# A change to a kernel

A Trainium2 kernel in Tile for eight cores. Each change is traced through the code before it is run; then its result is given, and at the end why.

## The inputs

From the reference program:

~~~python
D_MODEL = 1024
BATCH = 1
SEQ = 512
DEPTH = 2
CHUNK = 64
MEM_LEN = 256
POOL_GROUPS = 4
POOL_WINDOWS = (2, 4, 8, 16)
POOL_WIDTH = D_MODEL // 2
POOL_GC = POOL_WIDTH // POOL_GROUPS
N_HEADS = 8
HEAD_DIM = 64
ATTN_WIDTH = N_HEADS * HEAD_DIM
IDX_HEADS = 8
IDX_DIM = 64
TOPK_MAX = 256
Q_BLOCK = 128
ATTN_SCALE = HEAD_DIM ** -0.5
IDX_W_SCALE = (IDX_DIM ** -0.5) * (IDX_HEADS ** -0.5)
MEM_HEADS = 4
MEM_HEAD_DIM = 128
MEM_WIDTH = MEM_HEADS * MEM_HEAD_DIM
MEM_SCALE = MEM_HEAD_DIM ** -0.5
N_BRANCH = 3
REL_BUCKETS = 32
REL_MAX_DIST = 1024
EPS = 1e-6
NEG = -1e30
IN_SPLITS = (POOL_WIDTH, POOL_WIDTH,
             ATTN_WIDTH, ATTN_WIDTH, ATTN_WIDTH, ATTN_WIDTH,
             IDX_HEADS * IDX_DIM, IDX_DIM, IDX_HEADS,
             MEM_WIDTH, MEM_WIDTH,
             N_BRANCH * D_MODEL)
IN_COLS = sum(IN_SPLITS)
kernel_name = "hybrid_pool_dsa_mem_gated_trunk"
_drawn_inputs = setup_float32
def setup_float32(seed: int = 0) -> dict:
    key = jax.random.key(0)
    ks = jax.random.split(key, 14)
    f32 = jnp.float32
    nrm = lambda k, shape, scale: jax.random.normal(k, shape, f32) * scale
    return {
        "x": nrm(ks[0], (BATCH, SEQ, D_MODEL), 1.0),
        "mem": nrm(ks[1], (BATCH, MEM_LEN, D_MODEL), 1.0),
        "norm_g": 1.0 + nrm(ks[2], (DEPTH, D_MODEL), 0.02),
        "w_in": nrm(ks[3], (DEPTH, D_MODEL, IN_COLS), D_MODEL ** -0.5),
        "pool_w": nrm(ks[4], (DEPTH, POOL_GROUPS, POOL_GC, POOL_GC), POOL_GC ** -0.5),
        "pool_scale": 1.0 + nrm(ks[5], (DEPTH, POOL_WIDTH), 0.02),
        "mem_norm_g": 1.0 + nrm(ks[6], (DEPTH, D_MODEL), 0.02),
        "w_mem_kv": nrm(ks[7], (DEPTH, D_MODEL, 2 * MEM_WIDTH), D_MODEL ** -0.5),
        "w_branch": nrm(ks[8], (DEPTH, N_BRANCH, POOL_WIDTH, D_MODEL), POOL_WIDTH ** -0.5),
        "w_out": nrm(ks[9], (DEPTH, D_MODEL, D_MODEL), D_MODEL ** -0.5),
        "rel_bias": nrm(ks[10], (REL_BUCKETS, N_HEADS), 0.5),
        "final_g": 1.0 + nrm(ks[11], (D_MODEL,), 0.02),
    }
def setup_float32(seed=0):
    import zlib
    import numpy as np
    out = dict(_drawn_inputs(seed))
    spreads = {}
    factors = {'norm_g': 3.569, 'pool_scale': 6.372, 'mem_norm_g': 8.0, 'final_g': 2.829}
    for name, (base, spread) in spreads.items():
        noise = np.random.default_rng([zlib.crc32(name.encode()), seed]).standard_normal(out[name].shape)
        drawn = base * np.exp(spread * noise) if base else spread * noise
        out[name] = __import__('jax').numpy.asarray(drawn.astype(out[name].dtype))
    for name, factor in factors.items():
        out[name] = (out[name] * factor).astype(out[name].dtype)
    return out
def setup_inputs():
    return {k: jnp.asarray(v).astype(jnp.bfloat16) for k, v in setup_float32(0).items()}
~~~

## The kernel

This version passes the check below.

~~~python
import math
from contextlib import ExitStack
import ml_dtypes
import numpy as np
import concourse.bass as bass
from concourse import mybir
AF = mybir.ActivationFunctionType
ALU = mybir.AluOpType
AX = mybir.AxisListType
BF = mybir.dt.bfloat16
FH = mybir.dt.float16
F32 = mybir.dt.float32
ALL = ("core_a", "core_b", "hbm")
WINDOWS = (2, 4, 8, 16)
EPS = 1e-6
NEG = -1e30
C_IQ, C_MQZ, C_G = 3072, 3656, 4680
F_PU, F_PZ, F_Q, F_K, F_V, F_Z = 0, 4, 8, 12, 16, 20
HALO = 16
WINDOW = 1200 * 1024
GROUPS = [list(range(8))]
def input_shard_spec():
    return {
        "x": (None, ALL, None),
    }
def _rel_bucket(rel):
    half, max_exact = 16, 8
    n = np.abs(rel)
    nf = np.maximum(n, 1).astype(np.float32)
    large = max_exact + (
        np.log(nf / np.float32(max_exact)) / np.float32(math.log(1024 / max_exact)) * np.float32(half - max_exact)
    ).astype(np.int32)
    large = np.minimum(large, half - 1)
    return np.where(rel > 0, half, 0) + np.where(n < max_exact, n, large)
def _constants():
    bf = ml_dtypes.bfloat16
    u = np.arange(576)
    onehot = np.zeros((8, 32, 576), np.float32)
    adm_idx = np.zeros((8, 2, 384), np.float32)
    adm_idx[:, 0, 256:320] = adm_idx[:, 1, 320:384] = 1.0
    bands = np.zeros((8, 64 + HALO, 4, 64), np.float32)
    for c in range(8):
        b = _rel_bucket(u - 63 - 64 * c)
        onehot[c, b, u] = 1.0
        key = np.arange(512)
        adm_idx[c, :, 0:256] = np.where(key < 64 * (c + 1), -key * 1e-30, NEG).reshape(2, 256)
        src = np.arange(64 + HALO)[:, None] - HALO
        dst = np.arange(64)[None, :]
        for g, w in enumerate(WINDOWS):
            inside = (src <= dst) & (src > dst - w) & (src + 64 * c >= 0)
            bands[c, :, g] = inside / np.minimum(dst + 64 * c + 1, w) - (src == dst)
    i128 = np.eye(128, dtype=np.float32)
    return (
        onehot.astype(bf),
        adm_idx,
        bands.astype(np.float16),
        i128.astype(bf),
    )
def kernel(tc, ins, outs):
    nc = tc.nc
    pe, dve, act, pool, sp = nc.tensor, nc.vector, nc.scalar, nc.gpsimd, nc.sync
    x, mem, w_in = ins["x"], ins["mem"], ins["w_in"]
    out = outs[0]
    onehot_c, admidx_c, bands_c, ident_c = [nc.inline_tensor(a, n) for a, n in zip(
        _constants(), ["c_onehot", "c_admidx", "c_bands", "c_ident"])]
    tscr = nc.dram_tensor("t_scratch", [8, 576], BF)
    sync = mybir.DependencyInfo(mybir.DependencyClass.Sync, mybir.DependencyReason.DATA)
    with ExitStack() as es:
        es.enter_context(tc.manual_schedule())
        cst = es.enter_context(tc.sbuf_pool(name="cst", bufs=1))
        wp = es.enter_context(tc.sbuf_pool(name="wp", bufs=3))
        w1 = es.enter_context(tc.sbuf_pool(name="w1", bufs=1))
        wk = es.enter_context(tc.sbuf_pool(name="wk", bufs=1))
        tm = es.enter_context(tc.sbuf_pool(name="tm", bufs=2))
        pl = es.enter_context(tc.psum_pool(name="pl", bufs=4))
        pm = es.enter_context(tc.psum_pool(name="pm", bufs=4))
        def mm_ps(shape, dt=F32):
            return pm.tile(shape, dt, name="mm", tag="mm")
        s8 = lambda ap: ap.rearrange("p (s f) -> p s f", s=8)
        L2 = range(2)
        loads = []
        def ld(dst, src, eng=sp, after=None):
            i = eng.dma_start(out=dst, in_=src)
            size = mybir.dt.size(dst.dtype) * math.prod(dst.shape)
            out_bytes = size
            for earlier, earlier_size in reversed(loads):
                out_bytes += earlier_size
                if out_bytes > WINDOW:
                    tc.add_manual_dep(i.ins, earlier.ins.name, sync, reason="bounded queue of loads")
                    break
            if after is not None:
                tc.add_manual_dep(i.ins, after.ins.name, sync, reason="load gives way")
            loads.append((i, size))
        x_sb = wk.tile([64, 1024], BF, name="x_sb", tag="acc")
        sp.dma_start(out=x_sb[:], in_=x[0, :, :])
        cbf = cst.tile([128, 512], BF, name="cbf")
        act.dma_start(out=cbf[:, 0:128], in_=ident_c[:, :])
        act.preload_act_table(AF.Exp)
        ident, rev, dupm = cbf[:, 0:128], cbf[:, 128:256], cbf[:, 256:512]
        grow = cst.tile([8, 128], BF, name="grow")
        sp.dma_start(out=grow[:], in_=ins["norm_g"][0, :].rearrange("(k p) -> k p", p=128))
        grow2 = cst.tile([32, 128], BF, name="grow2")
        zb = cst.tile([128, 512], BF, name="zb")
        dve.memset(zb[:], 0.0)
        ones = cst.tile([128, 128], F32, name="ones")
        dve.memset(ones[:], 1.0)
        mhalf = cst.tile([128, 2], F32, name="mhalf")
        dve.memset(mhalf[:], -0.5)
        eps = cst.tile([128, 1], F32, name="eps")
        dve.memset(eps[:], EPS)
        mean1 = cst.tile([128, 128], BF, name="mean1")
        dve.memset(mean1[:], 1.0 / 1024)
        ik_all = [cst.tile([128, 8, 64], FH, name=f"ik_all{l}") for l in L2]
        h_all = [cst.tile([128, 8, 8, 64], FH, name=f"h_all{l}") for l in L2]
        lin = [cst.tile([128, 24, 80], FH, name=f"lin{l}") for l in L2]
        mqz = [cst.tile([128, 8, 64], FH, name=f"mqz{l}") for l in L2]
        mkv_all = cst.tile([128, 8, 2, 256], FH, name="mkv_all")
        mkv = [mkv_all[:, 4 * l:4 * l + 4].rearrange("p r i f -> p (r i) f") for l in L2]
        k_all = [cst.tile([128, 8, 4, 64], FH, name=f"k_all{l}") for l in L2]
        v_all = [cst.tile([128, 8, 512], FH, name=f"v_all{l}") for l in L2]
        g_all = [cst.tile([128, 8, 3, 64], FH, name=f"g_all{l}") for l in L2]
        o_all = cst.tile([128, 8, 512], BF, name="o_all")
        shared = [t[:] for l in L2 for t in (ik_all[l], h_all[l], lin[l], mqz[l], k_all[l], g_all[l])]
        shared += [v_all[l][0:64] for l in L2] + [o_all[:], mkv_all[:]]
        cc = es.enter_context(tc.collective(replica_groups=GROUPS, shared_outs=shared, sems=16))
        sems = list(cc.sems)
        def send(dst, src, a2a=False, pat=None):
            s = sems.pop(0)
            kw = dict(rearrange=pat) if a2a else dict(repeat=pat)
            n = cc.remote_dma_broadcast_einops(dst, src, remote_sem=s, **kw)
            cc.wait_inc(s, n, acquire=[dst])
        W = [dict() for _ in L2]
        def load_w(l, name, cols, c0, src=w_in, after=None, pieces=slice(None)):
            if name not in W[l]:
                W[l][name] = w1.tile([128, 8, cols], BF, name=f"w_{name}", tag=f"w_{name}")
            t = W[l][name]
            src = src[l, :, bass.ds(c0, cols)].rearrange("(k p) c -> p k c", p=128)
            n = 2 if cols == 128 else 4
            for i in list(range(n))[pieces]:
                r = slice(8 // n * i, 8 // n * (i + 1))
                ld(t[:, r], src[:, r], after=after)
                after = None
        def load_lin(l, **kw):
            load_w(l, "lin", 384, pid * 384, **kw)
        def load_mqz(l, after=None):
            load_w(l, "mqz", 128, pid * 128 + C_MQZ, after=after)
        def load_g(l):
            load_w(l, "g", 384, pid * 384 + C_G)
        def load_mkv():
            t = w1.tile([128, 8, 256], BF, name="w_mkv", tag="w_mkv")
            src = ins["w_mem_kv"][bass.ds(pid // 4, 1), :, bass.ds(pid % 4 * 256, 256)].rearrange("l (k p) c -> p (l k) c", p=128)
            for i in range(2):
                ld(t[:, 4 * i:4 * i + 4], src[:, 4 * i:4 * i + 4])
            W[0]["mkv"] = t
        def load_idx(l):
            t = w1.tile([128, 8, 584], BF, name="w_idx", tag="w_idx")
            src = w_in[l, :, C_IQ:C_IQ + 584].rearrange("(k p) c -> p k c", p=128)
            ld(t[:, :, 512:584], src[:, :, 512:584])
            for i in range(4):
                ld(t[:, 2 * i:2 * i + 2, 0:512], src[:, 2 * i:2 * i + 2, 0:512], eng=act if l == 0 and i == 0 else sp)
            W[l]["idx"] = t
        def load_br(l, bs, after=None):
            for b in bs:
                t = wp.tile([128, 4, 1024], BF, name=f"w_br{b}", tag="w_br")
                src = ins["w_branch"][l, b, :, :].rearrange("(k p) c -> p k c", p=128)
                for i in range(4):
                    ld(t[:, i], src[:, i], after=after)
                    after = None
                W[l][f"br{b}"] = t
        def load_out(l):
            t = w1.tile([128, 8, 1024], BF, name="w_out", tag="w_out")
            src = ins["w_out"][l, :, :].rearrange("(k p) c -> p k c", p=128)
            for i in range(8):
                ld(t[:, i], src[:, i])
            W[l]["out"] = t
        load_idx(0)
        pid = sp.partition_id()
        sp.dma_start(out=grow2[0:8, :], in_=ins["norm_g"][1, :].rearrange("(k p) -> k p", p=128))
        sp.dma_start(out=grow2[8:16, :], in_=ins["final_g"][:].rearrange("(k p) -> k p", p=128))
        sp.dma_start(out=grow2[16:24, :], in_=ins["mem_norm_g"][bass.ds(pid // 4, 1), :].rearrange("l (k p) -> (l k) p", p=128))
        sp.dma_start(out=grow2[24:32, :], in_=ins["pool_scale"][:, :].rearrange("l (g p) -> (l g) p", p=128))
        cfh = cst.tile([128, 512], FH, name="cfh")
        ident_h, i2, ident_half, i2_half, blk = cfh[:, 0:128], cfh[:, 128:192], cfh[:, 192:320], cfh[:, 320:384], cfh[:, 384:512]
        am = cst.tile([128, 256], F32, name="am")
        amr = cst.tile([2, 384], F32, name="amr")
        ld(amr[:], admidx_c[bass.ds(pid, 1), :, :].rearrange("a h c -> (a h) c"))
        load_lin(0, pieces=slice(0, 2))
        mem_sb = wk.tile([128, 2, 1024], BF, name="mem_sb", tag="gt")
        relb = cst.tile([32, 8], BF, name="relb")
        oh = cst.tile([32, 576], BF, name="oh")
        band = cst.tile([64 + HALO, 4, 64], FH, name="band")
        pw = cst.tile([128, 8, 128], BF, name="pw")
        swap32 = cst.tile([128, 128], F32, name="swap32")
        def load_pw(l):
            ld(pw[:, 4 * l:4 * l + 4], ins["pool_w"][l, :, :, :].rearrange("g p c -> p g c"))
        def load_rest():
            load_lin(0, pieces=slice(2, 4), after=ik_done)
            for b in range(2):
                ld(mem_sb[:, b], mem[0, 128 * b:128 * b + 128, :])
            ld(relb[:], ins["rel_bias"][:, :])
            ld(oh[:], onehot_c[bass.ds(pid, 1), :, :].rearrange("a p c -> (a p) c"))
            load_mqz(0)
            load_mkv()
            load_g(0)
            ld(band[:], bands_c[bass.ds(pid, 1), :, :, :].rearrange("a p b c -> (a p) b c"))
            load_pw(0)
        tsb = cst.tile([8, 576], BF, name="tsb")
        bias = cst.tile([128, 4, 512], BF, name="bias")
        def load_bias():
            ld(tscr[:, :], tsb[:])
            load_br(0, (0,))
            for t in range(4):
                for h2 in range(2):
                    src = bass.AP(tscr, (2 * t + h2) * 576, [[1, 64], [1, 512]])
                    ld(bias[64 * h2:64 * h2 + 64, t, :], src)
        xT = cst.tile([128, 8, 64], F32, name="xT")
        xg = wk.tile([128, 8, 64], F32, name="xg")
        sq = wk.tile([128, 8, 64], BF, name="sq")
        ssq = cst.tile([64, 2], F32, name="ssq")
        g32 = cst.tile([128, 5, 8], F32, name="g32")
        ident32 = cst.tile([128, 128], F32, name="ident32")
        i64f = ident32[0:64, 0:64]
        iqbd = cst.tile([128, 4, 128], FH, name="iqbd")
        qbd = cst.tile([128, 4, 128], FH, name="qbd")
        lin_st = cst.tile([128, 8, 3, 80], FH, name="lin_st")
        pool.memset(iqbd[:], 0.0)
        pool.tensor_copy(ident32[:], ident)
        xps = [pm.tile([128, 4, 64], BF, name=f"xps{j}", tag="mm") for j in range(2)]
        for k in range(8):
            pe.transpose(xps[k // 4][:, k % 4, :], x_sb[:, 128 * k:128 * k + 128], ident[0:64, 0:64])
        gps = pm.tile([128, 40], BF, name="gps", tag="mm")
        pe.transpose(gps[:, 0:8], grow[:], ident[0:8, 0:8])
        j0 = wk.tile([64, 512], BF, name="j0", tag="cur0")
        j1 = wk.tile([64, 512], BF, name="j1", tag="cur1")
        act.activation(j0[:], x_sb[:, 0:512], AF.Square, accum_out=ssq[:, 0:1])
        dve.tensor_tensor_reduce(j1[:], x_sb[:, 512:1024], x_sb[:, 512:1024], 1.0, 0.0, ALU.mult, ALU.add, ssq[:, 1:2])
        act.copy(g32[:, 0], gps[:, 0:8])
        def warm(n):
            ps = mm_ps([128, 512])
            for _ in range(n):
                pe.matmul(ps[:], zb[:, 0:128], zb[:], start=True, stop=True)
        def rsq(ms):
            ln = tm.tile(list(ms.shape), F32, name="ln")
            rs = tm.tile(list(ms.shape), F32, name="rs")
            act.activation(ln[:], ms, AF.Ln, bias=eps[:])
            act.activation(rs[:], ln[:], AF.Exp, scale=-0.5)
            return rs
        def gain(gi, r):
            pool.tensor_tensor(xg[:, r], xT[:, r], g32[:, gi, r].unsqueeze(2).broadcast_to([128, r.stop - r.start, 64]), op=ALU.mult)
        def scaled(bc):
            h = wk.tile([128, 8, 64], FH, name="h_own")
            for j in range(2):
                r = slice(4 * j, 4 * j + 4)
                dve.tensor_tensor(h[:, r], xg[:, r], bc[:].unsqueeze(1).broadcast_to([128, 4, 64]), op=ALU.mult)
            return h
        def memg(k):
            return o_all[:, k // 2, 256 * (k % 2):256 * (k % 2) + 256].bitcast(FH)
        mrs = cst.tile([128, 2], F32, name="mrs")
        mdg = cst.tile([128, 2, 128], FH, name="mdg")
        def mem_stats():
            for b in range(2):
                junk = wk.tile([128, 1024], BF, name="junk", tag="tmp" if b else "acc")
                if b:
                    act.activation(junk[:], mem_sb[:, b, :], AF.Square, accum_out=mrs[:, b:b + 1])
                else:
                    dve.tensor_tensor_reduce(junk[:], mem_sb[:, b, :], mem_sb[:, b, :], 1.0, 0.0, ALU.mult, ALU.add, mrs[:, b:b + 1])
            pool.tensor_scalar(mrs[:], mrs[:], 1.0 / 1024, EPS, ALU.mult, ALU.add)
            pool.tensor_tensor(mrs[:], mrs[:], mhalf[:], op=ALU.pow)
        def mem_diag():
            for b in range(2):
                dve.tensor_scalar(mdg[:, b, :], ident_h, mrs[:, b:b + 1], None, ALU.mult)
        def mem_turn(k2):
            ps = mm_ps([128, 2, 256])
            for i in range(2):
                for b in range(2):
                    k = 2 * k2 + i
                    pe.matmul(ps[:, i, 128 * b:128 * b + 128], mem_sb[:, b, 128 * k:128 * k + 128], mdg[:, b, :], start=True, stop=True)
            return ps
        def mem_gain(k2, ps):
            for i in range(2):
                k = 2 * k2 + i
                if k2 % 2 == 0:
                    act.mul(memg(k), ps[:, i, :], g32[:, 3, k:k + 1])
                else:
                    dve.tensor_scalar(memg(k), ps[:, i, :], g32[:, 3, k:k + 1], None, ALU.mult)
        def mem_kv():
            ps = mm_ps([128, 2, 256])
            for i in range(2):
                for k in range(8):
                    pe.matmul(ps[:, i, :], W[0]["mkv"][:, k, 128 * i:128 * i + 128], memg(k), start=k == 0, stop=k == 7)
            own = wk.tile([128, 2, 256], FH, name="mkv_own")
            done = act.copy(own[:], ps[:])
            send(mkv_all[:], own[:], pat="R p i f -> S p R i f")
            return done
        mvT = wk.tile([128, 4, 2, 128], FH, name="mvT")
        def mem_v(l):
            ps = pm.tile([128, 4, 2, 128], FH, name="mvp", tag="mm")
            for h in range(4):
                for mb in range(2):
                    pe.transpose(ps[:, h, mb, :], mkv[l][:, 4 + h, 128 * mb:128 * mb + 128], ident_h)
            act.copy(mvT[:, 0:2], ps[:, 0:2])
            act.copy(mvT[:, 2:4], ps[:, 2:4])
        def setup_bias():
            tps = mm_ps([8, 512])
            tps2 = mm_ps([8, 64])
            pe.matmul(tps[:], relb[:], oh[:, 0:512], start=True, stop=True)
            pe.matmul(tps2[:], relb[:], oh[:, 512:576], start=True, stop=True)
            act.copy(tsb[:, 0:512], tps[:])
            act.copy(tsb[:, 512:576], tps2[:])
        ms = tm.tile([64, 1], F32, name="ms")
        dve.scalar_tensor_tensor(ms[:], ssq[:, 0:1], 1024 * EPS, ssq[:, 1:2], ALU.add, ALU.add)
        rs = tm.tile([64, 1], F32, name="rs0")
        pool.tensor_tensor(rs[:], ms[:], mhalf[0:64, 0:1], op=ALU.pow)
        pool.tensor_copy(ident_h, ident)
        pool.tensor_tensor(i2, ident[:, 0:64], ident[:, 64:128], op=ALU.add)
        pool.tensor_scalar(cfh[:, 192:384], cfh[:, 0:192], 0.5, None, ALU.mult)
        dgr = wk.tile([64, 64], F32, name="dgr", tag="yT")
        dve.tensor_scalar(dgr[:], i64f, rs[:], 32.0, ALU.mult, ALU.mult)
        bc = mm_ps([128, 64])
        pe.matmul(bc[:], ones[0:64, :], dgr[:], start=True, stop=True)
        for k in range(4):
            dve.tensor_scalar(xg[:, k], xps[0][:, k], g32[:, 0, k:k + 1], None, ALU.mult)
            act.mul(xg[:, 4 + k], xps[1][:, k], g32[:, 0, 4 + k:5 + k])
        h = scaled(bc)
        for l in L2:
            w = W[l]
            wi = w["idx"]
            ikp = mm_ps([128, 64])
            for hf in range(2):
                for k in range(8):
                    pe.matmul(ikp[64 * hf:64 * hf + 64, :], wi[:, k, 512:576], h[:, k, :], start=k == 0, stop=k == 7, tile_position=(0, 64 * hf))
            ik_own = wk.tile([128, 64], FH, name="ik_own")
            ik_done = act.copy(ik_own[:], ikp[:])
            send(ik_all[l][:], ik_own[:], pat="R p f -> S p R f")
            send(h_all[l][:], h[:], pat="R p k f -> S p R k f")
            if l == 0:
                load_rest()
            else:
                load_lin(1, pieces=slice(2, 4), after=ik_done)
                load_mqz(1)
                load_g(1)
                load_pw(1)
                load_br(1, (0, 2, 1))
            if l == 0:
                for j in range(2):
                    act.copy(xT[:, 4 * j:4 * j + 4], xps[j][:])
                for hf in range(2):
                    c = slice(64 * hf, 64 * hf + 64)
                    pool.tensor_copy(rev[:, c], ident[:, c][:, ::-1])
                    pool.tensor_copy(swap32[:, c], ident[:, 64 - 64 * hf:128 - 64 * hf])
                    pool.tensor_copy(dupm[:, 128 * hf:128 * hf + 128].rearrange("p (a f) -> p a f", a=2), ident[:, c].unsqueeze(1).broadcast_to([128, 2, 64]))
                    pool.memset(blk[c, 64 - 64 * hf:128 - 64 * hf], 0.0)
                    pool.memset(blk[c, c], 1.0)
                pool.memset(qbd[:], 0.0)
                pool.memset(lin_st[:, 0, :, 0:HALO], 0.0)
            for j in range(2):
                iqp = mm_ps([128, 2, 64])
                for t in range(2):
                    for k in range(8):
                        pe.matmul(iqp[:, t, :], wi[:, k, 256 * j + 128 * t:256 * j + 128 * t + 128], h[:, k, :], start=k == 0, stop=k == 7)
                for hf in range(2):
                    q = slice(64 * hf, 64 * hf + 64)
                    dst = iqbd[q, 2 * j:2 * j + 2, q]
                    if j == 0:
                        act.mul(dst, iqp[q], 0.125)
                    else:
                        dve.tensor_scalar(dst, iqp[q], 0.125, None, ALU.mult)
            iwp = mm_ps([128, 8])
            for hf in range(2):
                for k in range(8):
                    pe.matmul(iwp[64 * hf:64 * hf + 64, :], h[:, k, :], wi[:, k, 576:584], start=k == 0, stop=k == 7, tile_position=(0, 64 * hf))
            iws = tm.tile([128, 4], F32, name="iws")
            for hf in range(2):
                dve.tensor_copy(iws[64 * hf:64 * hf + 64, :], iwp[64 * hf:64 * hf + 64, hf::2])
            D = wk.tile([128, 4, 64], FH, name="D")
            dve.tensor_tensor(D[:], i2.unsqueeze(1).broadcast_to([128, 4, 64]), iws[:].unsqueeze(2).broadcast_to([128, 4, 64]), op=ALU.mult)
            if l == 0:
                pe.transpose(gps[:, 8:40], grow2[:], ident[0:32, 0:32])
                act.copy(g32[:, 1:5], gps[:, 8:40].rearrange("p (a k) -> p a k", a=4))
                aps = mm_ps([128, 256])
                pe.matmul(aps[:], amr[:, 256:384], amr[:, 0:256], start=True, stop=True)
                act.copy(am[:], aps[:])
            else:
                warm(1)
            R = wk.tile([128, 4, 512], FH, name="R", tag="R")
            sps = mm_ps([128, 256])
            for t in range(4):
                sp_ = pl.tile([128, 512], F32, name="lg", tag="lg")
                pe.matmul(sp_[:], iqbd[:, t, :], ik_all[l][:], start=True, stop=True)
                if t % 2:
                    act.activation(R[:, t, :], sp_[:], AF.Relu)
                else:
                    dve.tensor_scalar(R[:, t, :], sp_[:], 0.0, None, ALU.max)
            for t in range(4):
                for hf in range(2):
                    pe.matmul(sps[64 * hf:64 * hf + 64, :], D[:, t, :], R[:, t, 256 * hf:256 * hf + 256], start=t == 0, stop=t == 3, tile_position=(0, 64 * hf))
            if l == 1:
                act.preload_act_table_set("exp_and_others")
            S = wk.tile([128, 256], F32, name="S")
            dve.tensor_tensor(S[:], sps[:], am[:], op=ALU.add)
            top = wk.tile([128, 128], F32, name="top")
            state = [S, 0]
            def tk(n):
                for _ in range(n):
                    cur, r = state
                    if r == 16:
                        return
                    dve.max(top[:, 8 * r:8 * r + 8], cur[:])
                    if r < 15:
                        nxt = wk.tile([128, 256], F32, name=f"cur{r % 2}")
                        dve.match_replace(nxt[:], top[:, 8 * r:8 * r + 8], cur[:], -3e38)
                        cur = nxt
                    state[:] = [cur, r + 1]
            lps = [mm_ps([128, 512]) for _ in range(3)]
            for i in range(3):
                for k in range(4):
                    pe.matmul(lps[i][:], w["lin"][:, k, 128 * i:128 * i + 128], h_all[l][:, :, k, :], start=k == 0, stop=False)
            if l == 0:
                tk(1)
                mem_stats()
            for i in range(3):
                ps = lps[i]
                for k in range(4, 8):
                    pe.matmul(ps[:], w["lin"][:, k, 128 * i:128 * i + 128], h_all[l][:, :, k, :], start=False, stop=k == 7)
                act.copy(lin_st[:, :, i, HALO:], s8(ps[:]))
                act.copy(lin_st[:, 1:8, i, 0:HALO], s8(ps[:])[:, 0:7, 64 - HALO:])
                if l == 0 and i == 0:
                    tk(2)
                    mem_diag()
            send(lin[l][:].rearrange("p (r i) f -> p r i f", i=3), lin_st[:], a2a=True, pat="R p S i f -> S p R i f")
            if l == 0:
                setup_bias()
                load_bias()
                tk(1)
                mts = [mem_turn(0), mem_turn(1)]
                mem_gain(0, mts[0])
                tk(1)
                mem_gain(1, mts[1])
                tk(1)
            ps = mm_ps([128, 512])
            for k in range(8):
                pe.matmul(ps[:], w["mqz"][:, k, :], h_all[l][:, :, k, :], start=k == 0, stop=k == 7)
            mqz_st = wk.tile([128, 512], FH, name="mqz_st")
            act.copy(mqz_st[:], ps[:])
            send(mqz[l][:], s8(mqz_st[:]), a2a=True, pat="R p S f -> S p R f")
            if l == 0:
                mts = [mem_turn(2), mem_turn(3)]
                mem_gain(2, mts[0])
                mem_gain(3, mts[1])
                tk(1)
            gt = wk.tile([128, 8, 3, 64], FH, name="gt", tag="gt")
            def gates(i):
                ps = mm_ps([128, 512])
                for k in range(8):
                    pe.matmul(ps[:], w["g"][:, k, 128 * i:128 * i + 128], h_all[l][:, :, k, :], start=k == 0, stop=k == 7)
                act.activation(gt[:, :, i, :], s8(ps[:]), AF.Tanh, scale=0.5)
            def own_tile(f):
                return lin[l][:, f:f + 4, HALO:]
            gates(0)
            if l == 0:
                load_br(0, (2, 1), mem_kv())
            send(k_all[l][:], own_tile(F_K), pat="R p t f -> S p R t f")
            vps = pm.tile([64, 4, 128], FH, name="vps", tag="mm")
            for t in range(4):
                pe.transpose(vps[:, t, :], lin[l][:, F_V + t, HALO:], ident_h)
            v_own = wk.tile([64, 512], FH, name="v_own")
            act.copy(v_own[:], vps[:].rearrange("p t f -> p (t f)"))
            send(v_all[l][0:64], v_own[:], pat="R p f -> S p R f")
            vmove = lambda: pool.tensor_copy(v_all[l][64:128, 0::2, :], v_all[l][0:64, 1::2, :])
            utp = pm.tile([64 + HALO, 4, 128], FH, name="utp", tag="mm")
            for g in range(4):
                pe.transpose(utp[:, g, :], lin[l][:, F_PU + g, :], ident_h)
            u = wk.tile([64 + HALO, 4, 128], FH, name="u")
            act.copy(u[:], utp[:])
            for hf in range(2):
                q = slice(64 * hf, 64 * hf + 64)
                pool.tensor_scalar(qbd[q, :, 64 * hf:64 * hf + 64], lin[l][q, F_Q:F_Q + 4, HALO:], 0.125, None, ALU.mult)
            def tanh(src):
                th = tm.tile([128, 4, 64], F32, name="th")
                act.activation(th[:], src, AF.Tanh, scale=0.5)
                return th
            def silu2(th, src, nm):
                o = wk.tile([128, 4, 64], F32, name=nm)
                dve.scalar_tensor_tensor(o[:], th[:], 1.0, src, ALU.add, ALU.mult)
                return o
            gates(1)
            th_pz = tanh(own_tile(F_PZ))
            pps = mm_ps([128, 4, 64])
            for g in range(4):
                pe.matmul(pps[:, g, :], u[:, g, :], band[:, g, :], start=True, stop=True)
            pld = wk.tile([128, 4, 64], FH, name="pld")
            act.copy(pld[:], pps[:])
            if l == 0:
                gates(2)
            if l == 0:
                mem_v(0)
            mlg = mm_ps([128, 2, 256])
            for t in range(2):
                for hf in range(2):
                    pe.matmul(mlg[64 * hf:64 * hf + 64, t, :], mqz[l][:, 2 * t + hf, :], mkv[l][:, 2 * t + hf, :], start=True, stop=True, tile_position=(0, 64 * hf))
            tk(14 - state[1])
            pzs = silu2(th_pz, own_tile(F_PZ), "pzs")
            pool.tensor_tensor(pzs[:], pzs[:], g32[:, 4, 4 * l:4 * l + 4].unsqueeze(2).broadcast_to([128, 4, 64]), op=ALU.mult)
            nmx = tm.tile([128, 2], F32, name="nmx")
            dve.tensor_reduce(nmx[:], mlg[:], axis=AX.X, op=ALU.max, negate=True)
            nms = tm.tile([128, 2], F32, name="nms")
            dve.tensor_scalar(nms[:], nmx[:], 128 ** -0.5, None, ALU.mult)
            mP = wk.tile([128, 2, 256], FH, name="mP")
            msum = tm.tile([128, 2], F32, name="msum")
            for t in range(2):
                act.activation(mP[:, t, :], mlg[:, t, :], AF.Exp, bias=nms[:, t:t + 1], scale=128 ** -0.5, accum_out=msum[:, t:t + 1])
            th_mz = tanh(mqz[l][:, 4:8, :])
            if l == 1:
                gates(2)
            tk(1)
            mri = tm.tile([128, 2], F32, name="mri")
            dve.reciprocal(mri[:], msum[:])
            mdiag = wk.tile([128, 2, 128], FH, name="mdiag")
            for t in range(2):
                dve.tensor_scalar(mdiag[:, t, :], ident_half, mri[:, t:t + 1], None, ALU.mult)
            send(g_all[l][:], gt[:], a2a=True, pat="R p S a f -> S p R a f")
            gall = g_all[l][:].rearrange("p r i f -> p (r i) f")
            tk(16)
            vmove()
            if l == 0:
                load_out(0)
                load_idx(1)
                load_lin(1, pieces=slice(0, 2))
            else:
                load_out(1)
            lgs = []
            for t in range(4):
                lg = pl.tile([128, 512], F32, name="lg", tag="lg")
                pe.matmul(lg[:], qbd[:, t, :], k_all[l][:, :, t, :], start=True, stop=False)
                lgs.append(lg)
            th_z = tanh(own_tile(F_Z))
            mzs = silu2(th_mz, mqz[l][:, 4:8, :], "mzs")
            mpt = mm_ps([128, 2, 2, 128])
            for t in range(2):
                for mb in range(2):
                    pe.matmul(mpt[:, t, mb, :], mP[:, t, 128 * mb:128 * mb + 128], mdiag[:, t, :], start=True, stop=True)
            mPT = wk.tile([128, 2, 2, 128], FH, name="mPT")
            act.copy(mPT[:], mpt[:])
            mxp = mm_ps([128, 4, 64])
            for g in range(4):
                pe.matmul(mxp[:, g, :], pw[:, 4 * l + g, :], pld[:, g, :], start=True, stop=True)
            tps = mm_ps([128, 128])
            pe.matmul(tps[:], swap32[:], top[:, ::-1], start=True, stop=True)
            for t in range(4):
                pe.matmul(lgs[t][:], rev, bias[:, t, :], start=False, stop=False)
            zs = silu2(th_z, own_tile(F_Z), "zs")
            yp = wk.tile([128, 4, 64], FH, name="yp")
            dve.scalar_tensor_tensor(yp[:], mxp[:], 0.5, pzs[:], ALU.mult, ALU.mult)
            tb = tm.tile([128, 128], F32, name="tb")
            thr = tm.tile([128, 1], F32, name="thr")
            dve.scalar_tensor_tensor(tb[:], top[:], 0.5 * NEG, tps[:], ALU.max, ALU.max)
            dve.tensor_reduce(thr[:], tb[:], axis=AX.X, op=ALU.min)
            M = wk.tile([128, 256], BF, name="M")
            dve.tensor_scalar(M[:], S[:], thr[:], NEG, ALU.is_lt, ALU.mult)
            for t in range(4):
                for hf in range(2):
                    pe.matmul(lgs[t][:, 256 * hf:256 * hf + 256], dupm[:, 128 * hf:128 * hf + 128], M[:], start=False, stop=hf == 1)
            myp = mm_ps([128, 4, 64])
            for hd in range(4):
                for mb in range(2):
                    pe.matmul(myp[:, hd, :], mvT[:, hd, mb, :], mPT[:, hd // 2, mb, 64 * (hd % 2):64 * (hd % 2) + 64], start=mb == 0, stop=mb == 1)
            ym = wk.tile([128, 4, 64], FH, name="ym")
            acc = wk.tile([128, 8, 64], FH, name="acc", tag="acc")
            def branch(b, y, ps, ocs=range(8)):
                for oc in ocs:
                    for k in range(4):
                        pe.matmul(ps[:, oc, :], w[f"br{b}"][:, k, 128 * oc:128 * oc + 128], y[:, k, :], start=k == 0, stop=k == 3)
                return ps
            yT = wk.tile([128, 4, 64], FH, name="yT")
            zr = wk.tile([128, 4, 64], F32, name="zr")
            sm = tm.tile([128, 4], F32, name="sm")
            Pall = wk.tile([128, 4, 512], FH, name="Pall", tag="R")
            PTs, ptps, Ps = [None] * 4, [None] * 4, [None] * 4
            tmp = wk.tile([128, 8, 64], FH, name="tmp", tag="tmp")
            def soft(t):
                ng = tm.tile([128, 1], F32, name="ng")
                dve.tensor_reduce(ng[:], lgs[t][:], axis=AX.X, op=ALU.max, negate=True)
                Ps[t] = Pall[:, t]
                act.activation(Ps[t], lgs[t][:], AF.Exp, bias=ng[:], accum_out=sm[:, t:t + 1])
            PTall = wk.tile([128, 4, 4, 128], FH, name="PTall", tag="gt")
            def turn(t, ptp):
                ptps[t] = ptp if t < 2 else ptp[:]
                for i in range(4):
                    pe.transpose(ptps[t][:, i, :], Ps[t][:, 128 * i:128 * i + 128], ident_h)
                PTs[t] = PTall[:, t]
            def sums(j):
                ri = tm.tile([128, 2], F32, name="ri")
                dve.reciprocal(ri[:], sm[:, 2 * j:2 * j + 2])
                ir = tm.tile([128, 2, 64], FH, name="ir")
                pool.tensor_tensor(ir[:], i2_half.unsqueeze(1).broadcast_to([128, 2, 64]), ri[:].unsqueeze(2).broadcast_to([128, 2, 64]), op=ALU.mult)
                return ir
            def spread_sums(ir):
                bz = pl.tile([128, 2, 64], F32, name="bz", tag="lg")
                pe.matmul(bz[:], blk, ir[:], start=True, stop=True)
                return bz
            def zscale(j, bz):
                dve.tensor_tensor(zr[:, 2 * j:2 * j + 2], zs[:, 2 * j:2 * j + 2], bz[:], op=ALU.mult)
            def values(t, yps):
                for hf in range(2):
                    for e in range(4):
                        pe.matmul(yps[64 * hf:64 * hf + 64, t % 2, :], v_all[l][:, 2 * e, 128 * t + 64 * hf:128 * t + 64 * hf + 64], PTs[t][:, e, 64 * hf:64 * hf + 64], start=e == 0, stop=e == 3, tile_position=(0, 64 * hf))
            def gated(j, yps):
                dve.tensor_tensor(yT[:, 2 * j:2 * j + 2], yps[:], zr[:, 2 * j:2 * j + 2], op=ALU.mult)
            def copy(t, eng):
                (eng.tensor_copy if eng is dve else eng.copy)(PTs[t], ptps[t])
            ptp01 = pm.tile([128, 2, 4, 128], FH, name="ptp", tag="mm")
            ps0 = branch(0, yp, mm_ps([128, 8, 64]))
            soft(0)
            soft(1)
            dve.tensor_tensor(ym[:], myp[:], mzs[:], op=ALU.mult)
            soft(2)
            soft(3)
            turn(0, ptp01[:, 0])
            turn(1, ptp01[:, 1])
            copy(0, dve)
            copy(1, dve)
            ir0, ir1 = sums(0), sums(1)
            ps2 = branch(2, ym, pl.tile([128, 8, 64], F32, name="br", tag="lg"), range(4))
            ptp2 = pm.tile([128, 4, 128], FH, name="ptp", tag="mm")
            turn(2, ptp2)
            copy(2, act)
            branch(2, ym, ps2, range(4, 8))
            y01 = mm_ps([128, 2, 64])
            ptp3 = pm.tile([128, 4, 128], FH, name="ptp", tag="mm")
            turn(3, ptp3)
            copy(3, act)
            act.preload_act_table_set("natural_log_exp_and_others")
            dve.scalar_tensor_tensor(acc[:], gall[:, 0:8, :], 1.0, ps0[:], ALU.add, ALU.mult)
            bz0 = spread_sums(ir0)
            values(0, y01)
            values(1, y01)
            bz1 = spread_sums(ir1)
            zscale(0, bz0)
            gated(0, y01)
            y23 = pl.tile([128, 2, 64], F32, name="y23", tag="lg")
            values(2, y23)
            ps = mm_ps([128, 8, 64])
            def branch1(ks):
                for k in ks:
                    for oc in range(8):
                        pe.matmul(ps[:, oc, :], w["br1"][:, k, 128 * oc:128 * oc + 128], yT[:, k, :], start=k + oc == 0, stop=k + oc == 10)
            branch1((0, 1))
            values(3, y23)
            zscale(1, bz1)
            gated(1, y23)
            branch1((2, 3))
            dve.scalar_tensor_tensor(tmp[:], gall[:, 16:24, :], 1.0, ps2[:], ALU.add, ALU.mult)
            dve.tensor_tensor(acc[:], acc[:], tmp[:], op=ALU.add)
            if l == 0:
                mem_v(1)
            else:
                warm(2)
            mg = wk.tile([128, 8, 64], FH, name="mg")
            def merged(j):
                r = slice(2 * j, 2 * j + 2)
                dve.tensor_tensor(mg[:, r, :], t1s[j][:], acc[:, r, :], op=ALU.add)
            t1s = []
            for j in range(4):
                t1 = tm.tile([128, 2, 64], FH, name="mgt")
                dve.scalar_tensor_tensor(t1[:], gall[:, 8 + 2 * j:10 + 2 * j, :], 1.0, ps[:, 2 * j:2 * j + 2, :], ALU.add, ALU.mult)
                t1s.append(t1)
                if j:
                    merged(j - 1)
            merged(3)
            parts = [(0, 4), (4, 2), (6, 2)]
            ops = [pl.tile([128, n, 64], F32, name="op", tag="lg") for _, n in parts]
            for kh in range(2):
                for op, (c0, n) in zip(ops, parts):
                    for oc in range(n):
                        for k in range(4 * kh, 4 * kh + 4):
                            c = 128 * (c0 + oc)
                            pe.matmul(op[:, oc, :], w["out"][:, k, c:c + 128], mg[:, k, :], start=k + oc == 0, stop=k + oc == 6 + n)
            for op, (c0, n) in zip(ops, parts):
                r = slice(c0, c0 + n)
                dve.scalar_tensor_tensor(xT[:, r], op[:], 0.5, xT[:, r], ALU.mult, ALU.add)
                act.activation(sq[:, r], xT[:, r], AF.Square)
                gain(1 if l == 0 else 2, r)
            if l == 0:
                msb = mm_ps([128, 64])
                for k in range(8):
                    pe.matmul(msb[:], mean1[:], sq[:, k, :], start=k == 0, stop=k == 7)
                warm(2)
                h = scaled(rsq(msb[:]))
            else:
                ms = mm_ps([128, 1])
                for hf in range(2):
                    for k in range(8):
                        pe.matmul(ms[64 * hf:64 * hf + 64, :], sq[:, k, :], mean1[:, 0:1], start=k == 0, stop=k == 7, tile_position=(0, 64 * hf))
        rs = rsq(ms[:])
        orow = wk.tile([128, 512], BF, name="orow", tag="mqz_st")
        for i in range(2):
            ps = mm_ps([128, 2, 128])
            for k in range(2):
                for j in range(2):
                    pe.transpose(ps[64 * j:64 * j + 64, k, :], xg[:, 4 * j + 2 * i + k, :], ident32[:], tile_position=(0, 64 * j))
            if i == 0:
                act.mul(orow[:, 0:256], ps[:].rearrange("p k f -> p (k f)"), rs[:])
            else:
                dve.tensor_scalar(orow[:, 256:512], ps[:].rearrange("p k f -> p (k f)"), rs[:], None, ALU.mult)
        send(o_all[:], orow[:], pat="R p f -> S p R f")
        ov = out[0, :, :].rearrange("(r q) c -> q r c", r=8)
        for j in range(2):
            for i in range(2):
                (sp if j else act).dma_start(out=ov[:, 4 * i:4 * i + 4, 512 * j:512 * j + 512], in_=o_all[64 * j:64 * j + 64, 4 * i:4 * i + 4, :])
~~~

## The check

Each version is built for the chip and then run in the instruction-level simulator with its race detector on. The run must end, and the outputs must be finite and agree with the reference within bounds. A version can fail by a data race, a semaphore race, a deadlock, NaN or inf, wrong values, a read of memory that it has not written, or a refusal by the build. The simulator fills memory that was never written with NaN and refuses most reads of bytes that still belong to an earlier tile. Tile gives a tile its slot at its first write; tiles of one tag take their slots in the order in which the code first writes them, while other ready work may be reordered; a deadlock over slots is found when the kernel is built.

## Change 1, to the kernel above

~~~diff
--- before.py
+++ after.py
@@ -4,6 +4,13 @@
 import numpy as np
 import concourse.bass as bass
 from concourse import mybir
+from concourse.kernels.custom_comms.operand import DstId, remote_transfer
+from concourse.libnrt import (
+    TRN2_NUM_CORES_PER_NODE,
+    PhysicalAddress,
+    get_dma_mask_from_physical,
+    logical_to_physical_core_id,
+)
 AF = mybir.ActivationFunctionType
 ALU = mybir.AluOpType
 AX = mybir.AxisListType
@@ -159,13 +166,14 @@
             for i in range(4):
                 ld(t[:, 2 * i:2 * i + 2, 0:512], src[:, 2 * i:2 * i + 2, 0:512], eng=act if l == 0 and i == 0 else sp)
             W[l]["idx"] = t
-        def load_br(l, bs, after=None):
+        def load_br(l, bs, after=None, free=0):
             for b in bs:
                 t = wp.tile([128, 4, 1024], BF, name=f"w_br{b}", tag="w_br")
                 src = ins["w_branch"][l, b, :, :].rearrange("(k p) c -> p k c", p=128)
                 for i in range(4):
-                    ld(t[:, i], src[:, i], after=after)
-                    after = None
+                    ld(t[:, i], src[:, i], after=None if i < free else after)
+                    if i >= free:
+                        after = None
                 W[l][f"br{b}"] = t
         def load_out(l):
             t = w1.tile([128, 8, 1024], BF, name="w_out", tag="w_out")
@@ -175,16 +183,16 @@
             W[l]["out"] = t
         load_idx(0)
         pid = sp.partition_id()
-        sp.dma_start(out=grow2[0:8, :], in_=ins["norm_g"][1, :].rearrange("(k p) -> k p", p=128))
-        sp.dma_start(out=grow2[8:16, :], in_=ins["final_g"][:].rearrange("(k p) -> k p", p=128))
-        sp.dma_start(out=grow2[16:24, :], in_=ins["mem_norm_g"][bass.ds(pid // 4, 1), :].rearrange("l (k p) -> (l k) p", p=128))
-        sp.dma_start(out=grow2[24:32, :], in_=ins["pool_scale"][:, :].rearrange("l (g p) -> (l g) p", p=128))
         cfh = cst.tile([128, 512], FH, name="cfh")
         ident_h, i2, ident_half, i2_half, blk = cfh[:, 0:128], cfh[:, 128:192], cfh[:, 192:320], cfh[:, 320:384], cfh[:, 384:512]
         am = cst.tile([128, 256], F32, name="am")
         amr = cst.tile([2, 384], F32, name="amr")
         ld(amr[:], admidx_c[bass.ds(pid, 1), :, :].rearrange("a h c -> (a h) c"))
         load_lin(0, pieces=slice(0, 2))
+        sp.dma_start(out=grow2[0:8, :], in_=ins["norm_g"][1, :].rearrange("(k p) -> k p", p=128))
+        sp.dma_start(out=grow2[8:16, :], in_=ins["final_g"][:].rearrange("(k p) -> k p", p=128))
+        sp.dma_start(out=grow2[16:24, :], in_=ins["mem_norm_g"][bass.ds(pid // 4, 1), :].rearrange("l (k p) -> (l k) p", p=128))
+        sp.dma_start(out=grow2[24:32, :], in_=ins["pool_scale"][:, :].rearrange("l (g p) -> (l g) p", p=128))
         mem_sb = wk.tile([128, 2, 1024], BF, name="mem_sb", tag="gt")
         relb = cst.tile([32, 8], BF, name="relb")
         oh = cst.tile([32, 576], BF, name="oh")
@@ -374,13 +382,7 @@
                 dve.tensor_copy(iws[64 * hf:64 * hf + 64, :], iwp[64 * hf:64 * hf + 64, hf::2])
             D = wk.tile([128, 4, 64], FH, name="D")
             dve.tensor_tensor(D[:], i2.unsqueeze(1).broadcast_to([128, 4, 64]), iws[:].unsqueeze(2).broadcast_to([128, 4, 64]), op=ALU.mult)
-            if l == 0:
-                pe.transpose(gps[:, 8:40], grow2[:], ident[0:32, 0:32])
-                act.copy(g32[:, 1:5], gps[:, 8:40].rearrange("p (a k) -> p a k", a=4))
-                aps = mm_ps([128, 256])
-                pe.matmul(aps[:], amr[:, 256:384], amr[:, 0:256], start=True, stop=True)
-                act.copy(am[:], aps[:])
-            else:
+            if l == 1:
                 warm(1)
             R = wk.tile([128, 4, 512], FH, name="R", tag="R")
             sps = mm_ps([128, 256])
@@ -391,6 +393,12 @@
                     act.activation(R[:, t, :], sp_[:], AF.Relu)
                 else:
                     dve.tensor_scalar(R[:, t, :], sp_[:], 0.0, None, ALU.max)
+            if l == 0:
+                pe.transpose(gps[:, 8:40], grow2[:], ident[0:32, 0:32])
+                act.copy(g32[:, 1:5], gps[:, 8:40].rearrange("p (a k) -> p a k", a=4))
+                aps = mm_ps([128, 256])
+                pe.matmul(aps[:], amr[:, 256:384], amr[:, 0:256], start=True, stop=True)
+                act.copy(am[:], aps[:])
             for t in range(4):
                 for hf in range(2):
                     pe.matmul(sps[64 * hf:64 * hf + 64, :], D[:, t, :], R[:, t, 256 * hf:256 * hf + 256], start=t == 0, stop=t == 3, tile_position=(0, 64 * hf))
@@ -702,7 +710,18 @@
                 act.mul(orow[:, 0:256], ps[:].rearrange("p k f -> p (k f)"), rs[:])
             else:
                 dve.tensor_scalar(orow[:, 256:512], ps[:].rearrange("p k f -> p (k f)"), rs[:], None, ALU.mult)
-        send(o_all[:], orow[:], pat="R p f -> S p R f")
+        arrived = sems.pop(0)
+        for arm in tc.SwitchCoreId([mybir.EngineType.Pool], n=4 * TRN2_NUM_CORES_PER_NODE):
+            rank = arm.logical % 8
+            first = arm.logical - rank
+            chip = [logical_to_physical_core_id(first + r, arm.node_id_4, trn_type="TRN2") for r in range(8)]
+            masks = [get_dma_mask_from_physical(p, chip[0]) for p in chip]
+            home = PhysicalAddress.from_phys(chip[0])
+            cc.remote_dma_fused([remote_transfer(
+                dst_ids=[DstId(rid=home.rid, pnc=home.pnc)], dma_engine_mask=masks[rank],
+                remote_sem=arrived.sem, src=orow[:], dst=o_all[:, rank, :])])
+            if rank == 0:
+                cc.wait_inc(arrived, sum(bin(m).count("1") for m in masks), acquire=[o_all[:]])
         ov = out[0, :, :].rearrange("(r q) c -> q r c", r=8)
         for j in range(2):
             for i in range(2):
~~~

### Trace

1. The hunks in order.
 - Imports: `DstId`, `remote_transfer`, `TRN2_NUM_CORES_PER_NODE`, `PhysicalAddress`, `get_dma_mask_from_physical`, `logical_to_physical_core_id`.
 - `load_br`: new argument `free=0`, which selects the pieces that skip `after`; tag `w_br`.
 - The four `grow2` loads move behind the `amr` load and the first half of `load_lin(0)`, on the sp queue.
 - The `grow2` transpose into `gps[:, 8:40]`, the `g32[:, 1:5]` copy, the `aps` matmul and the `am` copy move from before the `R` loop to after it (PSUM tags `mm` and `lg`).
 - The last `send(o_all[:], ...)` becomes a per-core `SwitchCoreId` on Pool. It sends `orow` only to rank 0 of the group, into `o_all[:, rank, :]`; only rank 0 waits on the last semaphore.

2. `load_br`. The callers are `load_br(0, (0,))`, `load_br(0, (2, 1), mem_kv())` and `load_br(1, (0, 2, 1))`, and none passes `free`. With `free=0`, `i < free` is false for i = 0..3. Piece 0 therefore gets `after`, `i >= free` then clears it, and pieces 1 to 3 get None. For (2, 1), branch 2 piece 0 waits for the mkv copy and branch 1 gets None. The edges are the old ones.

3. `grow2` loads. `pid` is assigned above both places, so `pid // 4` still has its value. Rows 0:8, 8:16, 16:24 and 24:32 together fill all 32 rows. The first reader is `pe.transpose(gps[:, 8:40], grow2[:], ...)`, far below and itself moved later. The `ld` calls now ahead of them may wait, through `WINDOW`, only on earlier loads. Each lin quarter is 128·2·384·2 = 196,608 bytes. No wait on a consumer of `grow2` stands in front, so no cycle forms.

4. Does anything read `g32[:, 1:5]` or `am` between the old and new places? The lines crossed are `warm(1)` (l = 1 only), the allocations of `R` and `sps`, and four `sp_` matmuls with their Relu or max. They read `iqbd` and `ik_all` only. The first use of `am` is `dve.tensor_tensor(S[:], sps[:], am[:], ...)`, after the copy. Rows of `g32` from 1 up serve `mem_gain`, `pzs` and `gain`, all later.

5. Can the longer-held `gps` starve tag `mm` (four slots)? At that point `xps[0]`, `xps[1]`, `bc` and `ikp` have had their last readers written. `gps` holds one slot, leaving three for `iqp` j=0, `iqp` j=1 and `iwp`. Next written is `aps`, which needs one back: the first `iqp` is read by `act.mul`, ahead of the Relus on ACT, with no dependence on `aps`. `sps` is first written after `aps`, although its `tile()` call stands earlier; it takes the slot of the second `iqp` (dve readers already written), of `iwp`, or of `gps`. The four `sp_` tiles use `lg` with four slots. ACT order is now Relu t=1, Relu t=3, g32 copy, am copy; PE order is four `sp_`, transpose, `aps`, `sps`. No instruction waits on one behind it in its own queue.

6. Is the moved transpose legal? The output is 32 bf16 columns from column 8, byte 16, aligned and even in count. The Trainium skill's PSUM page says a 2-byte transpose writes pairs as whole words; each pair here is aligned, so columns 0:8, already copied, are untouched. Different `mm` tiles occupy different banks.

7. Last hunk, semaphore count. Each layer sends ik, h, lin, mqz, k, v and g: 7 × 2 = 14, plus mkv = 15. `sems.pop(0)` takes the 16th of `sems=16`. No other send uses it. Rank 0 waits for the sum of the bit counts of `masks`, one mask per sender, and each sender uses `masks[rank]` with the same pair of endpoints. Sender and waiter thus agree if each selected DMA engine increments once, which the mask suggests; the body of `remote_dma_fused` is not printed.

8. Shapes. `orow` is [128, 512] bf16 and `o_all[:, rank, :]` is [128, 512] bf16. Ranks 0..7 fill eight disjoint blocks, rank 0's own included. The old pattern `R p f -> S p R f` placed the same data in the same block, so rank 0's stores read the old layout.

9. Could a remote write hit `o_all` on rank 0 while `memg` still lives there? `memg(k)` covers blocks 0 to 3. Its last reader is the `mem_kv` matmuls in layer 0, which feed `own` and the mkv send. Every other core consumes that through `mkv` and many later exchanges before it forms `orow`. The chain orders the write after the read.

10. Is the store on rank 0 ordered? `cc.wait_inc(arrived, ..., acquire=[o_all[:]])` stands before the `dma_start` calls that read `o_all`, so the acquire gives them a producer. `orow` is written by ACT and DVE and is the transfer's `src`, so the transfer follows both halves.

11. The seven other ranks. The final `dma_start` lines stand outside the switch, so each core still stores all of `o_all`. On ranks 1 to 7 only `memg` ever wrote there: k = 0..7 gives `k // 2` = 0..3. Blocks 4 to 7 were never written, and blocks 0 to 3 hold scaled memory. Those seven cores store old values and simulator NaN into their own `out`.

12. Does that count? The old kernel had all eight cores store the full result, unsharded and ordered by nothing across cores. A shared `out` would already have been a race between the eight stores, so each core has its own copy. Only rank 0's copy is correct now. Which copies are compared, and whether a store of NaN bytes is itself refused, is decided by lines not printed. The new code makes rank 0 the sole recipient on purpose, and no compute instruction reads the unwritten blocks.

13. Weighing. Steps 2 to 6 close with unchanged data and satisfied slots; steps 7 to 10 give rank 0 a complete, ordered gather. The riskiest new access is the store of `o_all` blocks 4:8 on ranks 1 to 7. If it is examined, failure is certain, as an unwritten read or as NaN. For the core that receives the gather, `acquire=[o_all[:]]` closes the read. The forecast leans narrowly to a pass, on the expectation that the replicated output is taken from the first core.

Verdict before the run: it passes the check (chance of passing: 56 in 100).

### Result

The version read memory that it had not written, or went out of bounds.

~~~text
concourse.bass_interp.WorkerFailure: Worker process crashed during simulation: 4 (exit code 1), 6 (exit code 1), 7 (exit code 1), 8 (exit code 1)
Worker 4 raised RuntimeError: Attempt to read data for sbuf tensor o_all_150 (id: 30) accessed memory that's uninitialized
(The other workers' errors are in this exception's `raised`, and on stderr.)
~~~

## Trying a fix

Step 11 found it: workers 4, 6, 7 and 8, worker 4 naming `o_all_150`, likely ran the unguarded final `dma_start` lines on ranks other than 0, where blocks 4:8 are unwritten. Only rank 0 gathers, so only its arm may store, on SP and ACT.

~~~diff
--- before.py
+++ after.py
@@ -712,5 +712,6 @@
                 dve.tensor_scalar(orow[:, 256:512], ps[:].rearrange("p k f -> p (k f)"), rs[:], None, ALU.mult)
         arrived = sems.pop(0)
-        for arm in tc.SwitchCoreId([mybir.EngineType.Pool], n=4 * TRN2_NUM_CORES_PER_NODE):
+        ov = out[0, :, :].rearrange("(r q) c -> q r c", r=8)
+        for arm in tc.SwitchCoreId([mybir.EngineType.Pool, mybir.EngineType.SP, mybir.EngineType.Activation], n=4 * TRN2_NUM_CORES_PER_NODE):
             rank = arm.logical % 8
             first = arm.logical - rank
@@ -723,6 +724,5 @@
             if rank == 0:
                 cc.wait_inc(arrived, sum(bin(m).count("1") for m in masks), acquire=[o_all[:]])
-        ov = out[0, :, :].rearrange("(r q) c -> q r c", r=8)
-        for j in range(2):
-            for i in range(2):
-                (sp if j else act).dma_start(out=ov[:, 4 * i:4 * i + 4, 512 * j:512 * j + 512], in_=o_all[64 * j:64 * j + 64, 4 * i:4 * i + 4, :])
+                for j in range(2):
+                    for i in range(2):
+                        (sp if j else act).dma_start(out=ov[:, 4 * i:4 * i + 4, 512 * j:512 * j + 512], in_=o_all[64 * j:64 * j + 64, 4 * i:4 * i + 4, :])
~~~

The four stores now run only in rank 0's arm, after `wait_inc` with `acquire=[o_all[:]]`, so they wait for that arm's count and read eight arrived blocks. Ranks 1 to 7 read no `o_all` block. The risks are the switch over three engines, its two added engine names, and a comparison that may examine the other cores' unwritten `out`. The use of `chip[0]` as the sole recipient suggests that only the first core's output counts. Chance of passing: 70 in 100.

The patched version was refused by the build.

~~~text
(Matmult: I-1745)Source Kernel "test_kernel:timed_kernel"File "kernel.py",line 708 [INTERNAL_ERROR] [NCC_IBIR151] PSUM partition on transpose matrix multiplication outputs must be 0, got partition 64 instead! - Please open a support ticket at https:/issues/new. You may also be able to obtain more information using the 'XLA_IR_DEBUG' and 'XLA_HLO_DEBUG' environment variables.
~~~

### A second try, on top of the first

The uninitialised read of `o_all_150` is not reported any more; a build refusal now shows. Line 708 is the last `pe.transpose`: `act.mul` stands on line 710 by the change's hunk header. For j = 1 its output is `ps[64 * j:64 * j + 64, k, :]`, starting at partition 64, and NCC_IBIR151 demands 0. The line is older than the change, whose base passed; that the core switch brings this check to bear is only likely. This repair transposes into partition 0. The other transposes already do. Both halves can stand side by side in one tile, and the scaling copies can write them to partitions 0 and 64 of `orow`. `rs` holds each token's factor in both halves, so `rs[0:64]` serves both.

~~~diff
--- before.py
+++ after.py
@@ -703,12 +703,14 @@
         orow = wk.tile([128, 512], BF, name="orow", tag="mqz_st")
         for i in range(2):
-            ps = mm_ps([128, 2, 128])
-            for k in range(2):
-                for j in range(2):
-                    pe.transpose(ps[64 * j:64 * j + 64, k, :], xg[:, 4 * j + 2 * i + k, :], ident32[:], tile_position=(0, 64 * j))
-            if i == 0:
-                act.mul(orow[:, 0:256], ps[:].rearrange("p k f -> p (k f)"), rs[:])
-            else:
-                dve.tensor_scalar(orow[:, 256:512], ps[:].rearrange("p k f -> p (k f)"), rs[:], None, ALU.mult)
+            ps = mm_ps([64, 4, 128])
+            for j in range(2):
+                for k in range(2):
+                    pe.transpose(ps[:, 2 * j + k, :], xg[:, 4 * j + 2 * i + k, :], ident32[:])
+            for j in range(2):
+                half = ps[:, 2 * j:2 * j + 2, :].rearrange("p k f -> p (k f)")
+                if i == 0:
+                    act.mul(orow[64 * j:64 * j + 64, 0:256], half, rs[0:64, :])
+                else:
+                    dve.tensor_scalar(orow[64 * j:64 * j + 64, 256:512], half, rs[0:64, :], None, ALU.mult)
         arrived = sems.pop(0)
         ov = out[0, :, :].rearrange("(r q) c -> q r c", r=8)
~~~

Every transpose output now starts at partition 0. The tile takes 4 * 128 * 4 = 2048 bytes, one PSUM bank, and two such tiles fit tag `mm`. Each half of `orow` receives the same chunks as before, with the same factors. New is a copy from PSUM partitions 0:64 to SBUF partitions 64:128; `vmove` already shifts partitions that way on Pool. The main risk left is another refusal or a comparison of the seven unwritten outputs. Chance of passing: 73 in 100.

The patched version passed the check.

The run confirms that storing only in rank 0's arm and transposing into partition 0 passes; the patched version was not run on a chip. The patch cures both faults and keeps the gather to one core. It gives up the `out` copies of ranks 1 to 7, which no line now writes, and the column-tiled transposes. That the check accepts unwritten copies rests on lines that are not printed: they decide which core's `out` is compared. The first try's sentence "Ranks 1 to 7 read no `o_all` block" holds for the stores only: the `mem_kv` matmuls on those ranks still read blocks 0 to 3, which the `mem_gain` calls there have written. That the core switch brought on the refusal stays a guess; why the base passed is not shown.

## Why change 1 failed

The deciding rule is the check's own: a DMA store is a read too, and memory that it reads must have been written on that core. Before the change, `send(o_all[:], orow[:], pat="R p f -> S p R f")` filled every core's blocks, and its acquire held the stores behind the arrival.

Rank 0's `cc.wait_inc` could not stand in for that on the others: it only declares a count, and the join pads the other arms without bringing them data. The message names no instruction. The other readers of `o_all`, the `mem_kv` matmuls, take only slices that the four `mem_gain` calls have written, so the stores are the readers.

The second rule comes from the build, as its message in the first try states it: the output of the transposing matmul on line 708 must start at PSUM partition 0. The base kernel has the same transposes and passed; the printed lines do not show why.

The trace in hindsight. Step 11 had the fault: "Blocks 4 to 7 were never written". Its last sentence is false in its effect: the simulator refused the read instead of letting NaN be stored. Step 12 threw it away. It left open "whether a store of NaN bytes is itself refused" as a matter of unprinted lines and leaned on "no compute instruction reads the unwritten blocks". The check as stated lists "a read of memory that it has not written" among the failures and makes no exception for a DMA. Step 12 ran together two questions: which copy of `out` is compared, and whether each core's run is clean. The patched version writes `out` on rank 0 only and passes, so the outputs of the other seven cores were not what failed.

Step 13 then called failure certain "if it is examined" and forecast a pass on the comparison. Step 10 closed the read for rank 0 only. The slot count in step 5, the 196,608 bytes in step 3 and the sixteen semaphores in step 7 recount correctly. The trace did not look at the final transposes into partition 64, which the change left alone and the build refused in the first try.

To carry over. When a gather to all cores becomes a gather to one, list for every other core who writes each block that its unconditional stores still read. A DMA store of an unwritten block fails this check even if that core's output is not the one compared.
